# A change to a kernel

A Trainium2 kernel in raw Bass. Each change is traced through the code before it is run; then its result is given, and at the end why.

## The inputs

From the reference program:

~~~python
D_MODEL = 2048
BATCH = 1
SEQ = 128
DEPTH = 1
DEC_BATCH = 1
DEC_SEQ = 256
PAST_LEN = 128
GRID_W = 64
EPS = 1e-6
F32 = jnp.float32
SSD_HEADS = 16
SSD_HEADDIM = 64
SSD_INNER = SSD_HEADS * SSD_HEADDIM
SSD_GROUPS = 4
D_STATE = 64
CONV_W = 5
CHUNK = 128
XBC_DIM = SSD_INNER + 2 * SSD_GROUPS * D_STATE
N_HEADS = 16
KV_HEADS = 4
HEAD_DIM = 64
ATTN_INNER = N_HEADS * HEAD_DIM
KV_INNER = KV_HEADS * HEAD_DIM
Q_BLOCK = 128
ROPE_THETA = 10000.0
POOL_GROUPS = 4
POOL_INNER = 1024
POOL_GROUP_DIM = POOL_INNER // POOL_GROUPS
POOL_WINDOWS = (2, 4, 8, 16)
N_BRANCHES = 3
N_EXPERTS = 16
N_EXPERT_GROUPS = 4
EXPERTS_PER_GROUP = N_EXPERTS // N_EXPERT_GROUPS
TOP_K = 2
D_FF = 512
IN_SPLITS = (SSD_INNER, XBC_DIM, SSD_HEADS, SSD_HEADS, ATTN_INNER, KV_INNER, KV_INNER, POOL_INNER)
D_IN = SSD_INNER + XBC_DIM + 2 * SSD_HEADS + ATTN_INNER + 2 * KV_INNER + POOL_INNER + N_BRANCHES * D_MODEL
kernel_name = 'hybrid_dit_prefix_step'
~~~

The reference program's inputs, by name, type and shape:

~~~text
x_prompt: float32 [1, 128, 2048]
x_sample: float32 [1, 256, 2048]
cache_k: float32 [1, 1, 128, 4, 64]
cache_v: float32 [1, 1, 128, 4, 64]
state_ssd_fwd: float32 [1, 1, 16, 64, 64]
state_ssd_bwd: float32 [1, 1, 16, 64, 64]
c: float32 [1, 2048]
c_ctx: float32 [2048]
w_ada: float32 [1, 2048, 12288]
b_ada: float32 [1, 12288]
norm_mix: float32 [1, 2048]
norm_ffn: float32 [1, 2048]
w_in: float32 [1, 2048, 11296]
conv_w: float32 [1, 5, 1536]
conv_b: float32 [1, 1536]
a_log: float32 [1, 2, 16]
dt_bias: float32 [1, 2, 16]
d_skip: float32 [1, 16]
ssd_norm: float32 [1, 1024]
q_norm: float32 [1, 64]
k_norm: float32 [1, 64]
pool_w: float32 [1, 4, 256, 256]
pool_scale: float32 [1, 1024]
w_ssd_out: float32 [1, 1024, 2048]
w_attn_out: float32 [1, 1024, 2048]
w_pool_out: float32 [1, 1024, 2048]
w_out: float32 [1, 2048, 2048]
w_router: float32 [2048, 16]
b_router: float32 [16]
w_gate_ff: float32 [1, 16, 2048, 512]
w_up_ff: float32 [1, 16, 2048, 512]
w_down_ff: float32 [1, 16, 512, 2048]
norm_final: float32 [2048]
~~~

## The kernel

This version passes the check below. Parts that the changes do not touch are left out, as marked.

~~~python
import contextlib
import concourse.bass as bass
from concourse import mybir
from concourse.bass import ds
import numpy as np
F32 = mybir.dt.float32
F32R = mybir.dt.float32r
I32 = mybir.dt.int32
ACT = mybir.ActivationFunctionType
ALU = mybir.AluOpType
AX = mybir.AxisListType.X
P = 128
# ... lines 13 to 23 left out
NE, NG = 16, 4
# ... lines 25 to 58 left out
        self.at = (nc.sbuf_base + 63) // 32 * 32
# ... lines 60 to 78 left out
        self.bank = [nc.alloc_psum_tensor(f"bank{i}", [P, 512], F32) for i in range(8)]
# ... lines 80 to 222 left out
        S, keep, sem = N.S, N.keep, N.sem
# ... lines 224 to 227 left out
        after, N.at = N.at, S["xs_at"]
        S["hi"] = self.ohi = keep("ssd_out_hi", [P, 8, T], F32R)
        S["lo"] = self.olo = keep("ssd_out_lo", [P, 8, T], F32R)
        N.at = max(N.at, after)
# ... lines 232 to 243 left out
        N.at = csb_at
        self.dv, self.du, self.ds, self.dq, self.dp, self.dr, self.dsp = [
            keep("dt_" + n, [32, T], F32) for n in ("v", "u", "s", "q", "p", "r", "sp")]
        N.at = S["ptl_at"] = csb_at
        S["v"] = keep("v_heads", [P, 2, T], F32)
        N.at = N.merged_at
# ... lines 250 to 567 left out
    N.at = N.arena
    S = N.S = {}
# ... lines 570 to 577 left out
    N.at = S["xs_at"] - 4 * (PADW - 4) * 4
    acc = N.keep("conv_sums", [P, 2, PADW - 4], F32)
    th = N.keep("conv_tanh", [P, 2, PADW - 4], F32)
    N.at = S["q_at"]
    wdh = N.keep("w_dt_hi", [P, KB, P], F32R)
    wdl = N.keep("w_dt_lo", [P, KB, P], F32R)
    N.at = S["btok_at"]
# ... lines 585 to 955 left out
class Attention(Side):
    def __init__(self, N):
        self.N = N
        S, keep, sem = N.S, N.keep, N.sem
        self.q, self.kf, self.v = S["q"], S["kf"], S["v"]
        N.at = S["ptl_at"]
        self.ptl = keep("probs_t_lat", [P, 2, 3, T_LAT], F32)
        end, N.at = N.at, S["ptl_at"] + 2 * T * 4
        self.sq = keep("head_squares", [P, 2, T], F32)
        N.at = max(N.at, end)
        self.vt = keep("v_tok", [P, 4, 256], F32)
        S["gate_at"], N.at = N.at, N.arena
        at = N.at
        self.sel = keep("head_sel", [P, 10, 32], F32)
        self.selt = keep("head_sel_t", [32, 10, P], F32)
        end, N.at = N.at, at
        self.pr = keep("probs", [P, 4, T], F32)
        N.at = max(N.at, end)
# ... lines 974 to 977 left out
        self.mx, self.nmx, self.sm, self.rc = [keep("softmax_" + n, [P, 4], F32) for n in ("max", "bias", "sum", "rec")]
        assert N.at <= S["xs_at"]
        N.at = S["gate_at"]
# ... lines 981 to 1155 left out
        N.at = N.arena
        self.s_hi, self.s_lo = N.sem("heads_hi"), N.sem("heads_lo")
    def act(self, act):
        S = self.N.S
# ... lines 1160 to 1163 left out
        S = self.N.S
# ... lines 1165 to 1177 left out
        N.at = N.arena
        S = N.S = {}
# ... lines 1180 to 1183 left out
        self.at = (8, 8 + T_CTX + 8)
# ... lines 1185 to 1232 left out
                dst = self.sums[:, (w.bit_length() - 1) % 2]
                n -= w
                st.chain(V.tensor_tensor(dst[:, :, 0:n], src[:, :, 0:n], src[:, :, w:w + n], ALU.add))
                src, w = dst, 2 * w
            if i >= 2:
                dve.wait_ge(self.s_mm, 2 * i - 2)
            for (lo, hi), o in zip(SEG, self.at):
                st.did(V.tensor_tensor(self.dif[:, i % 2, :, lo:hi], src[:, :, o - win // 2:o - win // 2 + hi - lo],
                                       self.inv[:, g:g + 1, lo:hi].to_broadcast([P, 2, hi - lo]), ALU.mult))
            st.wait()
            for (lo, hi), o in zip(SEG, self.at):
                V.tensor_tensor(self.dif[:, i % 2, :, lo:hi], self.dif[:, i % 2, :, lo:hi], pad[:, :, o:o + hi - lo],
                                ALU.subtract).then_inc(self.s_dif, 1)
        def low(i):
            for e in range(2):
                b = 2 * POOL_ORDER[i] + e
                dve.wait_ge(self.s_hi, 2 * i + e + 1)
                V.scalar_tensor_tensor(out=self.olo[:, b, :], in0=self.bank(i, e), scalar=self.psc[:, b:b + 1],
                                       in1=self.ohi[:, b, :].bitcast(F32), op0=ALU.mult, op1=ALU.subtract).then_inc(self.s_lo, 1)
        dve.wait_ge(self.s_ld, 48)
        for u in range(self.STEPS):
            if u in self.SUMS:
                pooled(self.SUMS.index(u))
            if u in self.LOW:
                low(self.LOW.index(u))
            yield
    def pe(self, pe):
        for u in range(self.STEPS):
            if u in self.PRODUCTS:
                i = self.PRODUCTS.index(u)
                g = POOL_ORDER[i]
                if i == 0:
                    pe.wait_ge(self.s_ld, 48)
                pe.wait_ge(self.s_dif, 2 * i + 2)
                if i >= 2:
                    pe.wait_ge(self.s_lo, 2 * i - 2)
                for e in range(2):
                    for k in range(2):
                        last = self.N.nc.tensor.matmul(self.bank(i, e), self.pw[:, 2 * g + k, e * P:(e + 1) * P],
                                                       self.dif[:, i % 2, k, :], start=(k == 0), stop=(k == 1))
                    last.then_inc(self.s_mm, 1)
            if u == self.STEPS - 1:
                pe.wait_ge(self.s_lo, 2 * NG)
            yield
def split_merged_phase(N):
    nc = N.nc
    s_hi, s_lo, x_in = N.sem("merged_hi"), N.sem("merged_lo"), N.sem("x_again")
    with nc.Block() as block:
        @block.scalar
        def _(act):
            for b in range(4):
                nc.scalar.activation(N.hhi[:, 4 * b:4 * b + 4, :], N.merged[:, 4 * b:4 * b + 4, :], ACT.Copy, scale=0.5)\
                    .then_inc(s_hi, 1)
        @block.vector
        def _(dve):
            for b in range(4):
                q = slice(4 * b, 4 * b + 4)
                dve.wait_ge(s_hi, b + 1)
                nc.vector.scalar_tensor_tensor(out=N.hlo[:, q, :], in0=N.merged[:, q, :], scalar=0.5,
                                               in1=N.hhi[:, q, :].bitcast(F32), op0=ALU.mult, op1=ALU.subtract)\
                    .then_inc(s_lo, 1)
        @block.sync
        def _(sp):
            for b in range(4):
                sp.wait_ge(s_lo, b + 1)
                sp.dma_start(N.merged[:, 4 * b:4 * b + 4, :], N.io.x[:, 4 * b:4 * b + 4, :]).then_inc(x_in, 16)
            sp.wait_ge(x_in, 64)
def rank_steps(st, nc, v, ahead, after, before, rank):
    q = v.shape[1]
    shape = [P, q, 4, 4]
    vi, vj = v.unsqueeze(2).to_broadcast(shape), v.unsqueeze(3).to_broadcast(shape)
    st.did(nc.vector.tensor_tensor(ahead, vi, vj, ALU.is_gt))
    st.chain(nc.vector.tensor_tensor(after, vi, vj, ALU.is_ge))
    st.chain(nc.vector.tensor_tensor(after, after, ahead, ALU.subtract))
    st.chain(nc.vector.tensor_tensor(after, after, before.unsqueeze(1).to_broadcast(shape), ALU.mult))
    st.chain(nc.vector.tensor_tensor(ahead, ahead, after, ALU.add))
    st.chain(nc.vector.reduce_sum(rank, ahead, AX))
FF_ORDER = [(kind, j, u) for kind, j in (
    ("gate", 0), ("up", 0), ("gate", 1), ("down", 0), ("up", 1), ("gate", 2), ("down", 1), ("up", 2), ("gate", 3),
    ("up", 3), ("down", 2), ("down", 3)) for u in range(8)]
# ... lines 1313 to 1321 stand in the diff
        N.at, kept_top, N.top = N.arena, N.top, N.nc.sbuf_usable_end // 32 * 32
        N.gate_w = sb("half_gate_weights", [P, NCH, NE], F32)
        N.slot = sb("slot_in_group", [P, NCH, NG], F32)
        N.most = sb("most_in_group", [P, 1], I32)
        N.iota = sb("slot_numbers", [P, P], F32)
        self.sr = sb("slot_this_round", [P, NCH, NG], F32)
        self.gws = sb("slot_weights", [P, NG, 4], F32)
        self.gcur = sb("slot_weights_now", [P, 4], F32)
        pick_at = N.at
        self.pick = sb("pick", [P, NCH, NG + 2, P], F32R)
        place_at = N.at
        self.place = sb("place", [P, NG + 1, T], F32R)
        after, N.at = N.at, pick_at
        self.turn = sb("ident_and_w_router", [P, KB, P + NE], F32)
        assert N.at <= place_at
        N.at = place_at
        self.lgp = sb("logit_parts", [P, NCH * NE, KB], F32)
        self.xsq = sb("x_squares_out", [P, 2, T], F32)
        self.acc = sb("x_squares_sum", [P, T], F32)
        assert N.at <= after
        at = N.at = after
        self.xhi, self.xlo = [None, None], [None, None]
        for h in range(2):
            self.xhi[h], self.xlo[h] = sb(f"group_hi{h}", [P, KB, P], F32R), sb(f"group_lo{h}", [P, KB, P], F32R)
        self.th = sb("ff_tanh", [P, 512], F32)
        self.a1 = sb("ff_silu", [P, 512], F32)
        self.act = sb("ff_act", [P, 512], F32)
        self.ahi = [sb(f"ff_act_hi{h}", [P, 512], F32R) for h in range(2)]
        self.alo = [sb(f"ff_act_lo{h}", [P, 512], F32R) for h in range(2)]
        self.yhi, self.ylo = sb("ff_out_hi", [P, D], F32R), sb("ff_out_lo", [P, D], F32R)
        after, N.at = N.at, at
        self.y = sb("y_normed", [P, KB, T], F32)
        self.sq = sb("y_squares", [P, 4, T], F32)
        N.at = at
        self.shift = sb("shift_rows", [P, 2, KB, P + NE], F32)
        self.u = sb("x_scaled", [P, KB, T], F32)
        assert N.at <= kept_top
        self.h = sb("h_by_token", [P, 4, 2, P + NE], F32)
        self.rows = sb("shift_turned", [32, P], F32)
        self.br = sb("b_router_sb", [P, NE], F32)
        self.before = sb("index_before", [P, 4, 4], F32)
        self.tri = sb("tri_upto", [P, P], F32)
        self.const = sb("logit_const_parts", [P, 2 * NE], F32)
        self.rv, self.ry, self.rt = [sb("root_" + n, [P, NCH], F32) for n in ("v", "y", "t")]
        self.lt, self.ex, self.sc, self.bi, self.wt = [
            sb("router_" + n, [P, NCH * NE], F32) for n in ("logits", "exp", "scores", "biased", "weights")]
        self.ah, self.af = sb("rank_ahead", [P, 12, 4, 4], F32), sb("rank_equal", [P, 12, 4, 4], F32)
        self.rk, self.sel = sb("rank_in_group", [P, 12, 4], F32), sb("selected", [P, 12, 4], F32)
        self.gs, self.gr, self.gb = [sb("group_" + n, [P, NCH, NG], F32) for n in ("score", "rank", "best")]
        self.den = sb("weight_sum", [P, NCH], F32)
        self.cm = sb("most_f", [P, 1], F32)
        assert N.at <= kept_top
        N.at, N.top = after, kept_top
        names = ("picked", "place_tr", "place", "weights", "weights_sb", "steps", "gathered", "group_hi", "group_lo", "tanh",
                 "silu", "act", "act_tr", "act_hi", "act_lo", "y_hi", "y_lo", "scattered", "x_added", "gate_now", "zero",
                 "squares", "sums", "y", "y_stored")
        (self.s_pick, self.s_ptr, self.s_pl, self.s_w, self.s_ws, self.st_sem, self.s_ga, self.s_gh, self.s_gl, self.s_th,
         self.s_si, self.s_act, self.s_at, self.s_ah, self.s_al, self.s_yh, self.s_yl, self.s_sc, self.s_x,
         self.s_gc, self.s_zero, self.s_sq, self.s_sum, self.s_y, self.s_out) = [sem("ff_" + n) for n in names]
def out_phase(N, E):
    nc, io, xt, B, sem = N.nc, N.io, N.merged, N.bank, N.sem
    body, iters = len(OUT_ORDER), KB // 4
    tiles = N.tile0 + iters * body
    ada_end = OUT_ORDER.index(("ada", ADA_BODY - 1))
    own_end = [OUT_ORDER.index(("own", 2 * b + 1)) for b in range(4)]
    s_x, s_sq, s_u, s_acc, s_sum, s_mod = [sem("out_" + n) for n in ("x", "squares", "scaled", "acc", "sums", "mod_a")]
    s_ld, s_bt, s_rows, s_st, s_shift, s_zero, s_turn = [
        sem("out_" + n) for n in ("loads", "shift_tr", "shift_rows", "shift_stored", "shift_here", "zero", "turn")]
    s_cp, s_cs, s_cl = [sem("out_" + n) for n in ("const_parts", "const_sums", "const")]
    s_mm, s_h, s_hh, s_hl, s_lg = [sem("out_" + n) for n in ("turned", "h", "h_hi", "h_lo", "logit_parts")]
    s_lt, s_ex, s_gb, s_cu = [sem("out_" + n) for n in ("logits", "exp", "best", "cumsum")]
    units = [(q, c) for q in range(KB // 2) for c in range(NCH)]
    ring = ((2, 3, 4), (5, 6, 0))
    flat = io.scratch.rearrange("a c -> (a c)")[0:2 * KB * P]
    two = lambda b: b.rearrange("p (a f) -> p a f", a=2)
    scale = N.mods[:, 4 * KB:5 * KB, :]
    shift = N.mods[:, 3 * KB:4 * KB, :]
    def seg(c):
        return 0 if c * P < T_CTX else 1
    with nc.Block() as block:
# ... lines 1402 to 1609 left out
def expert_round(N, E, r):
    nc, B, body = N.nc, N.bank, NG // 2 * len(FF_ORDER)
    A, V = nc.scalar.activation, nc.vector
    g0 = NG * r
    GL = len(FF_ORDER)
    def picked(i, half):
        return (i * 2 + (g0 + half + 1)) * 8
    def scattered(i, half):
        return (max(i * 2 + half - 1, 0) + g0) * KB
    with nc.Block() as block:
# ... lines 1620 to 1639 left out
        def _(act):
            with in_round(N, act, r):
# ... lines 1642 to 1648 left out
                def group(i, half):
                    for t in range(GL):
# ... lines 1651 to 1654 left out
                        for j in range(4):
                            if t == GATE_END[j] + 2:
                                act.wait_ge(N.used, N.tiles_done(i, body, half * GL + GATE_END[j]))
                                act.wait_ge(E.s_si, i * 8 + ((g0 + half) * 4 + j + 1))
                                A(E.th[:, :], B[(0, 7)[j % 2]][:, :], ACT.Tanh, scale=0.5).then_inc(E.s_th, 1)
                            if t == ACT_TR[j]:
                                act.wait_ge(E.s_at, i * 8 + ((g0 + half) * 4 + j + 1))
                                A(E.ahi[j % 2][:, :], B[6][:, :], ACT.Copy).then_inc(E.s_ah, 1)
                        for p, (bank, _tiles, at) in enumerate(PICKS):
                            if t == at and i * 2 + half < NG - 1:
                                group_high(picked(i, half), p, bank, E.xhi[1 - half])
# ... lines 1666 to 1672 left out
                for p in range(8):
                    group_high(g0 * 8, p, p % 2, E.xhi[0])
# ... lines 1675 to 1679 left out
                for m in range(KB):
                    act.wait_ge(E.s_x, (NG - 1 + g0) * KB * 2 + 2 * m + 4)
# ... lines 1682 to 1685 left out
        def _(dve):
            with in_round(N, dve, r):
# ... lines 1688 to 1701 left out
                def group_low(n, p, bank, x, xh):
                    dve.wait_ge(E.s_gh, n + (p + 1))
                    V.tensor_tensor(x[:, 2 * p:2 * p + 2, :], B[bank][:, :].rearrange("p (a b) -> p a b", a=2)[:, :, 0:P],
                                    xh[:, 2 * p:2 * p + 2, :].bitcast(F32), ALU.subtract).then_inc(E.s_gl, 1)
# ... lines 1706 to 1717 left out
                def activate(i, half, j):
                    n = (g0 + half) * 4 + j
# ... lines 1720 to 1727 left out
                def group(i, half):
                    for t in range(GL):
                        if i * body + half * GL + t + LEAD < 2 * body:
                            N.dve_lo(dve, i, body, half * GL + t)
                        if t < 4 and i + half:
                            out_low((i * 2 + (g0 + half - 1)) * 4, t)
                        if t == 5:
                            dve.wait_ge(E.s_act, i * 8 + ((g0 + half) * 4 + 1))
                            dve.wait_ge(E.s_ws, g0 + NG)
                            V.tensor_copy(E.gcur[:, :], E.gws[:, ds(i * 2 + half, 1), :].rearrange("p a c -> p (a c)"))\
                                .then_inc(E.s_gc, 1)
                            dve.wait_ge(E.s_gc, i * 2 + (g0 + half + 1))
                        for m in range(KB):
                            if t == SCATTER_AT[m] and i + half:
                                add_block(scattered(i, half), m)
                        for j in range(4):
                            if t == min(UP_END[j] + 2, ACT_TR[j]):
                                activate(i, half, j)
                            if t == ACT_TR[j]:
                                dve.wait_ge(E.s_ah, i * 8 + ((g0 + half) * 4 + j + 1))
                                V.tensor_tensor(E.alo[j % 2][:, :], B[6][:, :], E.ahi[j % 2][:, :].bitcast(F32), ALU.subtract)\
                                    .then_inc(E.s_al, 1)
                        for p, (bank, _tiles, at) in enumerate(PICKS):
                            if t == at and i * 2 + half < NG - 1:
                                group_low(picked(i, half), p, bank, E.xlo[1 - half], E.xhi[1 - half])
                if r:
                    for t in range(-LEAD, 0):
                        N.dve_lo(dve, 0, body, t)
                for p in range(8):
                    group_low(g0 * 8, p, p % 2, E.xlo[0], E.xhi[0])
                for i in range(0, 2):
                    for half in range(2):
                        group(i, half)
                for c in range(4):
                    out_low((NG - 1 + g0) * 4, c)
                for m in range(KB):
                    add_block((NG - 1 + g0) * KB, m, (6, 7)[m % 2])
                dve.wait_ge(E.s_sum, KB * (r + 1))
                st.chain(V.tensor_scalar(N.rs_v[:, :], B[0][:, 0:T], 1.0 / D, EPS, ALU.mult, ALU.add))
                rsqrt_steps(dve, nc, st, N.rs_v[:, :], N.rstd[:, :], N.rs_t[:, :])
                assert st.n == STEPS * (r + 1)
                for k in range(KB):
                    V.scalar_tensor_tensor(out=E.y[:, k, :], in0=N.merged[:, k, :], scalar=N.gains[:, 2, k:k + 1],
                                           in1=N.rstd[:, :], op0=ALU.mult, op1=ALU.mult).then_inc(E.s_y, 1)
        @block.tensor
        def _(pe):
            with in_round(N, pe, r):
                def pick_block(g, k, bank, bl):
                    o = B[bank][:, bl * 256:(bl + 1) * 256]
                    for c in range(NCH):
                        tok = slice(c * P, (c + 1) * P)
                        rhs = E.pick[:, c, ds(g, 2), :].rearrange("p a s -> p (a s)")
                        nc.tensor.matmul(o, N.hhi[:, k, tok], rhs, start=(c == 0), stop=False)
                        last = nc.tensor.matmul(o, N.hlo[:, k, tok], rhs, start=False, stop=(c == NCH - 1))
                    return last
                def scatter(i, half, m, banks=(6,)):
                    n = scattered(i, half)
                    if m % 4 == 0:
                        pe.wait_ge(E.s_yl, (i * 2 + (g0 + half - 1)) * 4 + (m // 4 + 1))
                    pe.wait_ge(E.s_x, n * 2 + (2 * m + 4 - 2 * len(banks)))
                    o, f = B[banks[m % len(banks)]][:, 0:T], slice(m * P, (m + 1) * P)
                    rhs = E.place[:, ds(i * 2 + half, 1), :].rearrange("p a t -> p (a t)")
                    nc.tensor.matmul(o, E.yhi[:, f], rhs, start=True, stop=False)
                    nc.tensor.matmul(o, E.ylo[:, f], rhs, start=False, stop=True).then_inc(E.s_sc, 1)
                def product(i, t, out, parts, k0, first, last):
                    n = N.own(N.tile(i, body, t))
                    s = n % W
                    pe.wait_ge(N.lo_done, n + 1)
                    for kk in range(2):
                        (xh, xl), w = parts(k0 + kk), slice(kk * 512, kk * 512 + 512)
                        nc.tensor.matmul(out, xh, N.whi[:, s, w], start=(first and kk == 0), stop=False)
                        nc.tensor.matmul(out, xl, N.whi[:, s, w], start=False, stop=False)
                        ins = nc.tensor.matmul(out, xh, N.wlo[:, s, w], start=False, stop=(last and kk == 1))
                    ins.then_inc(N.used, 1)
                def of_group(half):
                    return lambda k: (E.xhi[half][:, k, :], E.xlo[half][:, k, :])
                def of_act(j):
                    return lambda k: (E.ahi[j % 2][:, k * P:(k + 1) * P], E.alo[j % 2][:, k * P:(k + 1) * P])
                def group(i, half):
                    pe.wait_ge(E.s_gl, picked(i, half))
# ... lines 1808 to 1813 stand in the diff
                                pe.wait_ge(E.s_x, scattered(i, half) * 2 + (2 * sum(at < t for at in SCATTER_AT if i + half) + 2))
                                pe.wait_ge(E.s_act, i * 8 + ((g0 + half) * 4 + jj + 2))
                                for q in range(4):
                                    last = nc.tensor.transpose(B[6][:, q * P:(q + 1) * P], E.act[:, q * P:(q + 1) * P],
                                                               N.ident[:, :])
                                last.then_inc(E.s_at, 1)
                        for p, (bank, tiles, _at) in enumerate(PICKS):
# ... lines 1821 to 1827 stand in the diff
                                last.then_inc(E.s_ga, 1)
                        if u == 0 and j > 0 and kind != "down" and i * 2 + half < NG - 1:
                            pe.wait_ge(E.s_gl, picked(i, half) + sum(at < t for _b, _t, at in PICKS))
                        if kind == "gate":
                            product(i, half * GL + t, B[(0, 7)[j % 2]][:, :], of_group(half), 2 * u, u == 0, u == 7)
                        elif kind == "up":
                            product(i, half * GL + t, B[1][:, :], of_group(half), 2 * u, u == 0, u == 7)
                        else:
                            if u == 0:
                                pe.wait_ge(E.s_al, i * 8 + ((g0 + half) * 4 + j + 1))
                            if j == 0 and u % 2 == 0 and i + half:
                                pe.wait_ge(E.s_yl, (i * 2 + (g0 + half - 1)) * 4 + (u // 2 + 1))
                            elif j == 0 and u == 0 and r:
                                pe.wait_ge(E.s_yl, g0 * 4)
                            product(i, half * GL + t, B[2 + u // 2][:, :], of_act(j), 2 * (u % 2), j == 0 and u % 2 == 0,
                                    j == 3 and u % 2 == 1)
                pe.wait_ge(E.s_pick, 12 * (r + 1))
                for g in range(NG):
                    for c in range(NCH):
                        last = nc.tensor.transpose(B[g][:, c * P:(c + 1) * P], E.pick[:, c, g, :].bitcast(F32), N.ident[:, :])
                    last.then_inc(E.s_ptr, 1)
                for g in range(NG):
                    for c in range(NCH):
                        last = nc.tensor.matmul(B[4][:, g * NE:(g + 1) * NE], E.pick[:, c, g, :].bitcast(F32), N.gate_w[:, c, :],
                                                start=(c == 0), stop=(c == NCH - 1))
                last.then_inc(E.s_w, 1)
                pe.wait_ge(E.s_pl, g0 + NG)
                pe.wait_ge(E.s_zero, 1)
                for p in range(8):
                    if p >= 2:
                        pe.wait_ge(E.s_gl, g0 * 8 + p - 1)
                    for bl in range(2):
                        last = pick_block(0, 2 * p + bl, p % 2, bl)
                    last.then_inc(E.s_ga, 1)
                for i in range(0, 2):
                    for half in range(2):
                        group(i, half)
                for m in range(KB + 2):
                    if m < KB:
                        scatter(2, 0, m, (6, 7))
                    if m >= 2:
                        pe.wait_ge(E.s_sq, KB * r + m - 1)
                        nc.tensor.matmul(B[0][:, 0:T], N.ones[:, :], E.sq[:, (m - 2) % 4, :], start=(m == 2), stop=(m == KB + 1))\
                            .then_inc(E.s_sum, 1)
    N.tile0 += 2 * body
def build(nc, io):
    N = Net(nc, io)
    mix_phase(N)
    merge_phase(N, N.S["hi"], N.S["lo"], True, "ssd", Attention(N))
    merge_phase(N, N.S["hi"], N.S["lo"], False, "attn", HeadsSplit(N))
    pooling = Pooling(N)
    merge_phase(N, N.S["hi"], N.S["lo"], False, "pool", pooling, 2 * POOL_BLOCKS)
    N.at = N.arena
    split_merged_phase(N)
    E = Experts(N)
    out_phase(N, E)
    for r in range(NCH):
        expert_round(N, E, r)
def blocks_a(w):
    k, n = w.shape
    return w.reshape(k // 1024, 8, P, n // P, P).transpose(3, 0, 2, 1, 4).reshape(n // P, k // 1024, P, TILE)
def blocks_b(w):
    k, n = w.shape
    return w.reshape(k // 256, 2, P, n // 512, 512).transpose(3, 0, 2, 1, 4).reshape(n // 512, k // 256, P, TILE)
def feature_major(x, blocks):
    return x.T.reshape(blocks, P, -1).transpose(1, 0, 2)
def by_block(v, blocks):
    return v.reshape(blocks, P).T
def lay_out(a):
    f = np.float32
    w_in = a["w_in"][0]
    edges = np.cumsum([0, 1024, 1536, 16, 16, 1024, 256, 256, 1024, 3 * D])
    z, xbc, dtf, dtb, q, k, v, pool, gates = [w_in[:, edges[i]:edges[i + 1]] for i in range(9)]
    q = q.reshape(D, HEADS, HD)[:, Q_HEADS].reshape(D, -1)
    w_attn = a["w_attn_out"][0].reshape(HEADS, HD, D)[Q_HEADS].reshape(-1, D)
    def flat(t):
        return t.reshape(-1, P, TILE)
    ada = flat(blocks_b(a["w_ada"][0]))
    def beside(order, own, chunk):
        n = sum(kind == "own" for kind, _ in order)
# ... lines 1908 to 1947 left out
        before=np.broadcast_to(np.tri(4, k=-1, dtype=f), (P, 4, 4)),
# ... lines 1949 to 1988 left out
~~~

## The check

Each version is built for the chip and then run in the instruction-level simulator with its race detector on. The run must end, and the outputs must be finite and agree with the reference within bounds. A version can fail by a data race, a semaphore race, a deadlock, NaN or inf, wrong values, a read of memory that it has not written, or a refusal by the build. The simulator fills memory that was never written with NaN and refuses most reads of bytes that still belong to an earlier tile.

## Change 1, to the kernel above

~~~diff
--- before.py
+++ after.py
@@ -1313,9 +1313,10 @@
 GATE_END = [FF_ORDER.index(("gate", j, 7)) for j in range(4)]
 UP_END = [FF_ORDER.index(("up", j, 7)) for j in range(4)]
 ACT_TR = [min(UP_END[j] + 5, FF_ORDER.index(("down", j, 0))) for j in range(4)]
-SCATTER_AT = [2, 4, 6, 8, 10, 12, 14, 16, 18, 25, 27, 29, 31, 33, 36, 39]
-PICKS = [(1, (24, 25), 26), (0, (27, 28), 29), (0, (31, 33), 34), (0, (35, 36), 37),
+SCATTER_AT = [3, 6, 9, 12, 15, 22, 32, 40, 46, 70, 73, 76, 79, 86, 89, 92]
+PICKS = [(1, (24, 25), 26), (0, (27, 28), 29), (0, (31, 33), 34), (0, (36, 37), 38),
          (1, (48, 49), 50), (7, (51, 52), 53), (7, (55, 57), 58), (7, (60, 61), 62)]
+PICK_AFTER = [max([0] + [q + 1 for q in range(p) if PICKS[q][0] == PICKS[p][0]]) for p in range(8)]
 class Experts:
     def __init__(self, N):
         sb, sem = N.keep, N.sem
@@ -1808,6 +1809,7 @@
                     for t, (kind, j, u) in enumerate(FF_ORDER):
                         for m in range(KB):
                             if t == SCATTER_AT[m] and i + half:
+                                pe.wait_ge(E.s_al, i * 8 + ((g0 + half) * 4 + sum(at < t for at in ACT_TR)))
                                 scatter(i, half, m)
                         for jj in range(4):
                             if t == ACT_TR[jj]:
@@ -1821,7 +1823,7 @@
                             if i * 2 + half == NG - 1:
                                 break
                             if t == tiles[0]:
-                                pe.wait_ge(E.s_gl, picked(i, half) + p)
+                                pe.wait_ge(E.s_gl, picked(i, half) + PICK_AFTER[p])
                             if t in tiles:
                                 last = pick_block(i * 2 + (half + 1), 2 * p + tiles.index(t), bank, tiles.index(t))
                             if t == tiles[1]:
~~~

### Trace

1. The diff, in order.
 - `SCATTER_AT` is respread from 2..39 to 3..92. It times scatters into bank 6, DVE's `add_block` calls, and the `s_x` count before the transposes.
 - `PICKS[3]` moves from (35,36)/37 to (36,37)/38 in bank 0.
 - `PICK_AFTER` is new.
 - PE gains an `s_al` wait before each in-group scatter.
 - The pick wait on `s_gl` changes from `+ p` to `+ PICK_AFTER[p]`.

2. Positions. Segments of eight start at gate0 0, up0 8, gate1 16, down0 24, up1 32, gate2 40, down1 48, up2 56, gate3 64, up3 72, down2 80, down3 88. So `GATE_END` = 7, 23, 47, 71, `UP_END` = 15, 39, 63, 79 and `ACT_TR` = 20, 44, 68, 84. DVE activates at 17, 41, 65, 81.

3. Can a scatter overwrite transposes in bank 6 before they are read? ACT reads them into `ahi`, then DVE, after `s_ah`, subtracts and increments `s_al`. In group (0,1) of round 0:
 - the scatter at 3 waits for 4+0;
 - at 22, 4+1;
 - at 46, 4+2;
 - at 70, 4+3;
 - at 86, 4+4.
 Each value covers every transpose already issued, so both reads are finished.

4. The reverse direction: the transpose wait uses `sum(at < t)`, giving 5, 8, 9 and 13 blocks at 20, 44, 68, 84. `s_x` starts a round's scatters at base 2, since scatter 0 needs `n*2+2` and the final ACT wait for block m is `2m+4`. Two per block plus 2 therefore means all issued blocks were added. This direction holds.

5. Does the added wait close a cycle? The scatter at 22 needs DVE's `s_al` from step 20, which needs ACT's step 20, which needs PE's transposes at 20. DVE's `add_block(5)` comes later, at 22. Similarly 46 follows 44, 70 follows 68 and 86 follows 84. No scatter shares a step with an activation or transpose. DVE issues weight low parts ahead by `LEAD`, before its step's scatter wait, so PE can reach that step. No cycle appears.

6. `PICK_AFTER` evaluates to [0,0,2,3,1,0,6,7]. Pick 2 reuses bank 0 after pick 1's low part, count 2; pick 3 after pick 2, count 3; pick 4 reuses bank 1 after pick 0, count 1. Picks 6 and 7 in bank 7 need 6 and 7. Each `group_low` waits `s_gh` first, so both readers of the reused bank are covered.

7. First uses: bank 1 at 24 and bank 0 at 27 follow up0/gate0, read by the activation at 17; PE waited `s_act` at 20. Bank 7 at 51 follows gate1's activation, covered by `s_act` at 44, as does bank 1 at 48. Pick 3 finishes at 38, and gate2 at 40 waits for four low parts. Up1 at 32 waits for two, gate3 at 64 for eight.

8. `yhi`/`ylo` now stay live until 92. Block m belongs to chunk m//4; chunk 3 is read at 79, 86, 89, 92. Its bank-5 replacement is complete only after product 95, and the Trainium skill's TensorE page says matmuls complete in program order. Earlier chunks' reads end even sooner relative to products 89, 91, 93. The `out_high` waits are left out, but any wait on its finished chunk covers these reads.

9. The epilogue: scatter (2,0) with two banks waits at m=0 for `n*2+0`. In round 0, n=48, so 96; blocks through 14 of the preceding scatter reach 96, while block 15 gives 98. Block 15 now lands in bank 6 at step 92, after the last transpose wait. Can epilogue block 0 overwrite it during DVE's read?

10. At m=0 PE also waits `s_yl` for `(4+g0-1)*4+1`, round 0: 13. That increment comes from `out_low` chunk 0 of the last group, issued by DVE after `add_block(15)` at 92. The VectorE queue is strict FIFO, and the skill's VectorE page describes a drain before a following operation starts. Issue order alone would not suffice, and that page warns a same-engine read-after-write is unsafe; here the earlier operation only reads bank 6. Its read precedes the later increment under that pipeline description. m=1 uses bank 7, and m=2 waits 100, hence block 0's addition.

11. Weighing: the counts and bank reuse close. The riskiest access is epilogue block 0 writing bank 6, closed by `s_yl` through DVE order rather than by its `s_x` threshold. A strict detector might object, as might an omitted `out_high` wait; a pass is forecast.

Verdict before the run: it passes the check (chance of passing: 72 in 100).

### Result

The version passed the check. It also gave the right result on a Trainium2 chip.

## Why change 1 passed

A near version failed with a data race:

~~~text
PsumBankConflict: PSUM bank conflict (core 0): PE WRITE(bank6) and the earlier DVE READ(bank6) both use PSUM bank 6, partitions 0-31, and nothing orders them: the earlier instruction is DVE instruction #1313 and engine PE is only synchronized with DVE instructions through #1311.
Prior Instruction I-16536 : DVE TensorTensor wait:S[ff_act_hi]>=5 out=[dt.float32r@ff_act_lo0_12108_set:[[512, 128], [1, 512]]] in=[dt.float32@bank6_set:[[512, 128], [1, 512]], dt.float32@ff_act_hi0_12106_set:[[512, 128], [1, 512]]] op=AluOpType.subtract  update:S[ff_act_lo]++1
[cut]
~~~

From that version to this one:

~~~diff
--- before.py
+++ after.py
@@ -1810,4 +1810,5 @@
                         for m in range(KB):
                             if t == SCATTER_AT[m] and i + half:
+                                pe.wait_ge(E.s_al, i * 8 + ((g0 + half) * 4 + sum(at < t for at in ACT_TR)))
                                 scatter(i, half, m)
                         for jj in range(4):
~~~

The easiest place to break is bank 6, which `scatter` shares with the activation transposes. `ACT_TR` is 20, 44, 68, 84, and DVE reads the transposed bank at `V.tensor_tensor(E.alo[j % 2][:, :], B[6][:, :], ...)`. With the new `SCATTER_AT`, scatter 5 falls at step 22, right after the transposes at 20.

In round 0, group (0,1), its `s_x` wait covers only block 4's addition, which DVE issued at step 15. The down0 product's `pe.wait_ge(E.s_al, ...)` comes at step 24, too late.

The near version lacked the one added line, and its message shows the gap: the unordered DVE read waits for `ff_act_hi` >= 5 and writes `ff_act_lo0`, which is j = 0 of that group. The message does not name the PE write, but the printed code leaves only scatter 5: it is PE's only bank-6 write between the transposes at 20 and the `s_al` wait at 24. The new wait asks `s_al` for 4 + 1 = 5, which that read itself posts.

In the earlier kernel the scatters after step 20 began at 25, behind down0's `s_al` wait, and ended at 39, before the transposes at 44.

The rule is the message's, and the Trainium skill's PSUM page agrees: two engines on one bank and quadrant must be ordered.

The trace in hindsight. Step 3 decided it: for scatters at 3, 22, 46, 70 and 86 the `s_al` values 4 to 8 recount correctly, and 5 at step 22 is what the near version missed. Step 5 rightly finds no cycle, though its remark on `LEAD` rests on left-out lines.

The `PICK_AFTER` values in step 6 recount to [0,0,2,3,1,0,6,7]. Step 11 ranks epilogue block 0 as the riskiest access; the run that failed points instead to the in-group scatters of step 3.

Steps 8 and 10 lean on `out_high` and `out_low` lines that are left out. The pass settles both for the check: no race was reported on `yhi`/`ylo` or on bank 6 in the epilogue.

To carry over. When PE writes into a shared PSUM bank are moved later in a schedule, list every read of that bank by another engine between the old and new places, and check that a wait that covers that read precedes each moved write.
